# A change to a kernel

A Trainium2 kernel in Tile for eight cores. Each change is traced through the code before it is run; then its result is given, and at the end why.

## The inputs

From the reference program:

~~~python
D_MODEL = 2048
BATCH = 1
SEQ = 512
DEPTH = 1
N_MIXERS = 4
N_HEADS = 16
HEAD_DIM = D_MODEL // N_HEADS
MLA_HEADS = 16
MLA_Q_LORA = 512
MLA_KV_LORA = 512
MLA_NOPE = 128
MLA_ROPE = 64
MLA_V = 128
ROPE_THETA = 10000.0
HGRN_EXPAND = 128
HGRN_HEADS = D_MODEL // HGRN_EXPAND
HGRN_KDIM = HGRN_EXPAND
HGRN_VDIM = D_MODEL // HGRN_HEADS
HGRN_CHUNK = 64
Q_BLOCK = 128
MOBA_BLOCK = 256
MOBA_TOPK = 3
MOBA_Q_CHUNK = 16
D_FF = 4 * D_MODEL
ALPHA = float((2 * DEPTH) ** 0.25)
BETA = float((8 * DEPTH) ** -0.25)
LN_EPS = 1e-5
RMS_EPS = 1e-6
N_MLA_LAYERS = len(range(0, DEPTH, N_MIXERS))
N_HGRN_LAYERS = len(range(1, DEPTH, N_MIXERS))
N_SB_LAYERS = len(range(2, DEPTH, N_MIXERS))
N_MOBA_LAYERS = len(range(3, DEPTH, N_MIXERS))
kernel_name = "hybrid_mla_hgrn2_stickbreak_moba_deepnorm"
F32 = jnp.float32
_drawn_inputs = setup_float32
def setup_float32(seed: int = 0) -> dict:
    key = jax.random.key(0)
    ks = jax.random.split(key, 20)
    def dense(k, shape, fan_in, scale=1.0):
        return jax.random.normal(k, shape, F32) * (scale * fan_in ** -0.5)
    def gain(k, shape):
        return 1.0 + 0.05 * jax.random.normal(k, shape, F32)
    D = D_MODEL
    mla_in_w = MLA_Q_LORA + MLA_KV_LORA + MLA_ROPE
    return {
        "x": jax.random.normal(ks[0], (BATCH, SEQ, D), F32),
        "mla_w_in": dense(ks[1], (N_MLA_LAYERS, D, mla_in_w), D),
        "mla_q_norm": gain(ks[2], (N_MLA_LAYERS, MLA_Q_LORA)),
        "mla_kv_norm": gain(ks[3], (N_MLA_LAYERS, MLA_KV_LORA)),
        "mla_w_uq": dense(ks[4], (N_MLA_LAYERS, MLA_Q_LORA, MLA_HEADS * (MLA_NOPE + MLA_ROPE)), MLA_Q_LORA),
        "mla_w_ukv": dense(ks[5], (N_MLA_LAYERS, MLA_KV_LORA, MLA_HEADS * (MLA_NOPE + MLA_V)), MLA_KV_LORA),
        "mla_w_o": dense(ks[6], (N_MLA_LAYERS, MLA_HEADS * MLA_V, D), MLA_HEADS * MLA_V, BETA),
        "hgrn_w_in": dense(ks[7], (N_HGRN_LAYERS, D, 4 * D), D),
        "hgrn_lb_logits": 0.1 * jax.random.normal(ks[8], (DEPTH, D), F32),
        "hgrn_o_norm": gain(ks[9], (N_HGRN_LAYERS, D)),
        "hgrn_w_o": dense(ks[10], (N_HGRN_LAYERS, D, D), D, BETA),
        "sb_w_in": dense(ks[11], (N_SB_LAYERS, D, 3 * D), D),
        "sb_w_o": dense(ks[12], (N_SB_LAYERS, D, D), D, BETA),
        "moba_w_in": dense(ks[13], (N_MOBA_LAYERS, D, 3 * D), D),
        "moba_w_o": dense(ks[14], (N_MOBA_LAYERS, D, D), D, BETA),
        "ln_g": gain(ks[15], (DEPTH, 2, D)),
        "ln_b": 0.02 * jax.random.normal(ks[16], (DEPTH, 2, D), F32),
        "mlp_w1": dense(ks[17], (DEPTH, D, D_FF), D),
        "mlp_w2": dense(ks[18], (DEPTH, D_FF, D), D_FF, BETA),
    }
def setup_float32(seed=0):
    import zlib
    import numpy as np
    out = dict(_drawn_inputs(seed))
    spreads = {}
    factors = {'mla_q_norm': 8.0, 'mla_kv_norm': 8.0}
    for name, (base, spread) in spreads.items():
        noise = np.random.default_rng([zlib.crc32(name.encode()), seed]).standard_normal(out[name].shape)
        drawn = base * np.exp(spread * noise) if base else spread * noise
        out[name] = __import__('jax').numpy.asarray(drawn.astype(out[name].dtype))
    for name, factor in factors.items():
        out[name] = (out[name] * factor).astype(out[name].dtype)
    return out
def setup_inputs():
    return {k: jnp.asarray(v).astype(jnp.bfloat16) for k, v in setup_float32(0).items()}
~~~

## The kernel

This version passes the check below.

~~~python
from functools import partial
import ml_dtypes
import numpy as np
import concourse.bass as bass
from concourse import mybir
BF = mybir.dt.bfloat16
F32 = mybir.dt.float32
F16 = mybir.dt.float16
ACT = mybir.ActivationFunctionType
ALU = mybir.AluOpType
AX = mybir.AxisListType
ET = mybir.EngineType
G8 = [list(range(8))]
ALPHA = float(2 ** 0.25)
LN_EPS = 1e-5
RMS_EPS = 1e-6
SCALE = float(192 ** -0.5)
CORES = ("core_a", "core_b", "hbm")
def input_shard_spec():
    return {
        "x": (None, "core_a", None),
        "mla_w_uq": (None, None, CORES),
        "mla_w_ukv": (None, None, CORES),
        "mla_w_o": (None, None, CORES),
        "mlp_w1": (None, None, CORES),
        "mlp_w2": (None, CORES, None),
    }
def rope_tables():
    inv = 1.0 / (10000.0 ** (np.arange(0, 64, 2, dtype=np.float32) / np.float32(64)))
    ang = np.arange(512, dtype=np.float32)[:, None] * inv[None, :].astype(np.float32)
    c, s = np.cos(ang).T, np.sin(ang).T
    return c, s
def kernel(tc, ins, outs):
    nc = tc.nc
    out = outs[0]
    x = ins["x"]
    nc.scalar.preload_act_table_set("natural_log_exp_and_others")
    with (
        tc.sbuf_pool(name="w", bufs=1) as wp,
        tc.sbuf_pool(name="t", bufs=2) as tp,
        tc.psum_pool(name="ps", bufs=8) as pp,
    ):
        def bank(dt=F32, n=512):
            return pp.tile([128, n], dt, name="bank", tag="bank")
        def sb(shape, dt, name, tag=None):
            return wp.tile(shape, dt, name=name, **({"tag": tag} if tag else {}))
        pid = nc.sync.partition_id()
        pid_dve = nc.vector.partition_id()
        quarter = pid % 4
        pr = np.arange(128)
        bf = ml_dtypes.bfloat16
        blk_np = ((pr[:, None] // 8 % 8 == pr[None, :] // 8 % 8) / 2048.0).astype(np.float32)
        sel8_np = (pr[None, :] % 8 == np.arange(8)[:, None]).astype(bf)
        rc, rs = rope_tables()
        tab_np = np.stack([rc, rs], 1).astype(np.float16)
        sign = np.where(pr // 32 % 2 == 0, 1.0, -1.0)
        rep_np = np.stack([np.eye(32)[:, pr % 32], np.eye(32)[:, pr % 32] * sign], 1).astype(np.float16)
        ones = sb([128, 128], BF, "ones")
        junk = sb([128, 512], BF, "junk")
        nc.vector.memset(junk[:], 0.0)
        nc.vector.memset(ones[:], 1.0)
        ident = sb([128, 128], BF, "ident")
        permq = sb([128, 128], BF, "permq")
        iv, pv = (a[:].rearrange("p (a s j) -> p a s j", a=2, s=2) for a in (ident, permq))
        maskU = sb([128, 2, 128], BF, "maskU")
        maskV = sb([128, 64], BF, "maskV")
        xs = [sb([128, 2048], BF, f"x{t}", f"yb{t}") for t in range(2)]
        win = sb([128, 16, 256], BF, "win", "hid")
        wrope = sb([128, 16, 16], BF, "wrope")
        w_in = ins["mla_w_in"][0].rearrange("(k p) c -> p k c", p=128)
        tabd = nc.inline_tensor(tab_np)
        for g in range(2):
            for t in range(2):
                nc.sync.dma_start(out=xs[t][:, g * 1024:g * 1024 + 1024], in_=x[0, t * 128:(t + 1) * 128, g * 1024:g * 1024 + 1024])
        for k, n in ((0, 4), (4, 4), (8, 4), (12, 2), (14, 2)):
            nc.sync.dma_start(out=win[:, k:k + n, :], in_=w_in[:, k:k + n, bass.ds(quarter * 256, 256)])
        vec = sb([40, 128], BF, "vec")
        vecO = sb([2, 128], BF, "vecO")
        rows = lambda a: a.rearrange("(k p) -> k p", p=128)
        wuq = sb([128, 4, 384], BF, "wuq", "wuq")
        nc.sync.dma_start(out=wrope[:], in_=w_in[:, :, bass.ds(quarter * 16 + 1024, 16)])
        nc.sync.dma_start(out=wuq[:], in_=ins["mla_w_uq"][0].rearrange("(k p) c -> p k c", p=128))
        tab32 = sb([32, 2, 512], F16, "tab32", "obuf")
        nc.sync.dma_start(out=tab32[:], in_=tabd[:])
        ktab = sb([128, 2, 2, 64], F16, "ktab", "rowsT")
        wkv = sb([128, 4, 512], BF, "wkv", "wkv")
        nc.sync.dma_start(out=vecO[:], in_=rows(ins["ln_g"][0, 0])[bass.ds(pid * 2, 2), :])
        def const(shape, dt, name, arr, tag=None):
            t = sb(shape, dt, name, tag)
            d = nc.inline_tensor(arr, name=name + "_d")
            nc.gpsimd.dma_start(out=t[:], in_=d[:])
            return t
        epsr = sb([128, 1], F32, "epsr")
        nc.vector.memset(epsr[:], RMS_EPS)
        epsl = sb([128, 1], F32, "epsl")
        nc.vector.memset(epsl[:], LN_EPS)
        big = sb([128, 4 * 2048], BF, "big")
        ag1 = [big[:, i * 2048:(i + 1) * 2048].bitcast(F16).rearrange("p (r f) -> p r f", r=8) for i in range(2)]
        krw = big[:, 4096:4352].bitcast(F16).rearrange("p (r f) -> p r f", r=8)
        xcT = sb([128, 2, 512], BF, "xcT")
        oT = [[sb([128, 8, 256], BF, f"oT{H}{h}") for h in range(2)] for H in range(2)]
        zTx = [sb([128, 8, 258], BF, f"zT0{c}") for c in range(2)]
        zT = [[a[:, :, 0:256] for a in zTx], [a[:] for a in oT[0]]]
        ob = [zT[t // 2][t % 2] for t in range(4)]
        rq = sb([128, 8, 2], F32, "rq")
        rx = [sb([128, 8, 4], F32, f"rx{H}") for H in range(2)]
        nN = oT[1][0][:, 0:4, :]
        shared = [big[:], xcT[:], rq[:]] + [b[:] for q in oT for b in q] + [a for a in zT[0]] + [b[:] for b in rx]
        wo = sb([128, 16, 256], BF, "wo")
        w1 = sb([128, 16, 1024], BF, "w1")
        w2 = sb([128, 8, 2048], BF, "w2")
        wor = ins["mla_w_o"][0].rearrange("(k p) c -> p k c", p=128)
        w1r = ins["mlp_w1"][0].rearrange("(k p) c -> p k c", p=128)
        w2r = ins["mlp_w2"][0].rearrange("(k p) c -> p k c", p=128)
        with (
            tc.collective(replica_groups=G8, shared_outs=shared, sems=40) as cc,
            tc.manual_schedule(engines={ET.PE, ET.Activation, ET.DVE, ET.Pool, ET.SP}),
        ):
            S = iter(cc.sems)
            def send(dst, src, how, **kw):
                s = next(S)
                inc = cc.remote_dma_broadcast_einops(dst, src, remote_sem=s, **how, **kw)
                return lambda: cc.wait_inc(s, inc, acquire=[dst])
            def sends(pairs, how, **kw):
                s = next(S)
                inc = sum(cc.remote_dma_broadcast_einops(d, a, remote_sem=s, **how, **kw) for d, a in pairs)
                return lambda: cc.wait_inc(s, inc, acquire=[d for d, a in pairs])
            AG = {"repeat": "R p f -> S p R f"}
            arrive = {}
            def gate(dst, src):
                nc.vector.tensor_copy(dst, src)
            nc.gpsimd.affine_select(out=ident[:], in_=ones[:], compare_op=ALU.is_equal, fill=0.0, base=0, pattern=[[-1, 128]], channel_multiplier=1)
            nc.gpsimd.dma_start(out=vec[0:4, :], in_=rows(ins["mla_q_norm"][0]))
            nc.gpsimd.dma_start(out=vec[4:8, :], in_=rows(ins["mla_kv_norm"][0]))
            nc.gpsimd.dma_start(out=vec[8:24, :], in_=rows(ins["ln_g"][0, 0]))
            nc.gpsimd.dma_start(out=vec[24:40, :], in_=rows(ins["ln_b"][0, 0]))
            for p in (slice(0, 64), slice(64, 128)):
                nc.gpsimd.affine_select(out=maskU[p], in_=ones[p, 0:1].unsqueeze(2).to_broadcast([64, 2, 128]), compare_op=ALU.is_ge, fill=0.0, base=-1, pattern=[[64, 2], [-1, 128]], channel_multiplier=1)
                nc.gpsimd.affine_select(out=maskV[p], in_=junk[p, 0:64], compare_op=ALU.is_ge, fill=-1e30, base=-1, pattern=[[-1, 64]], channel_multiplier=1)
            for i in range(2):
                nc.gpsimd.tensor_copy(pv[:, :, i], iv[:, :, 1 - i])
            krz = sb([128, 2, 512], F16, "krz")
            nc.gpsimd.memset(krz[:], 0.0)
            sel8 = const([8, 128], BF, "sel8", sel8_np)
            gbs = sb([8, 4, 256], BF, "gbs")
            for i, n in enumerate(("ln_g", "ln_b")):
                nc.gpsimd.dma_start(out=gbs[:, i::2, :], in_=ins[n][0].rearrange("i (b f) -> b i f", b=8))
            rep = const([32, 2, 128], F16, "rep", rep_np)
            def warm(n):
                b = bank()
                for i in range(n):
                    nc.tensor.matmul(b[:], ones[:, 0:128], junk[:], start=True, stop=True)
            warm(4)
            gbx = sb([128, 4, 256], BF, "gbx")
            def gains2():
                for i in range(2):
                    b = bank()
                    nc.tensor.matmul(b[:], sel8[:], gbs[:, 2 * i:2 * i + 2, :].rearrange("p i f -> p (i f)"), start=True, stop=True)
                    nc.scalar.activation(gbx[:, 2 * i:2 * i + 2, :].rearrange("p i f -> p (i f)"), b[:], ACT.Copy, scale=ALPHA if i == 0 else 1.0)
            xT = sb([128, 16, 256], BF, "xT", "xT2")
            for g in range(2):
                for t in range(2):
                    for lo, copy in ((8 * g, nc.vector.tensor_copy), (8 * g + 4, nc.scalar.copy)):
                        b = bank(BF, 1024)
                        for i in range(4):
                            nc.tensor.transpose(b[:, i * 128:(i + 1) * 128], xs[t][:, (lo + i) * 128:(lo + i + 1) * 128], ident[:])
                        copy(xT[:, lo:lo + 4, t * 128:(t + 1) * 128], b[:, 0:512].rearrange("p (k c) -> p k c", k=4))
            xo = sb([128, 16, 64], BF, "xo", "xo")
            nc.vector.tensor_copy(xo[:], xT[:, :, bass.ds((pid_dve % 4) * 64, 64)])
            p1 = sb([128, 2, 256], F16, "p1", "p1")
            gown = sb([128, 2], F32, "gown")
            sq = sb([128, 2, 256], BF, "sq", "sq")
            hps = [bank(), bank()]
            def mm1(c, ks):
                for k in ks:
                    nc.tensor.matmul(hps[c][:, 0:256], win[:, k, c * 128:(c + 1) * 128], xT[:, k, :], start=k == 0, stop=k == 15)
            def send_h(c):
                nc.scalar.activation(p1[:, c, :], hps[c][:, 0:256], ACT.Copy, scale=gown[:, c:c + 1])
                arrive["ag1", c] = send(ag1[c], p1[:, c, :], AG)
                nc.scalar.activation(sq[:, c, :], hps[c][:, 0:256], ACT.Square)
            mm1(0, range(0, 4))
            mm1(1, range(0, 4))
            mm1(0, range(4, 8))
            mm1(1, range(4, 6))
            bt = bank(BF, 1024)
            nc.tensor.transpose(bt[:, 0:40], vec[:], ident[0:40, 0:40])
            gv = sb([128, 42], F32, "gv")
            nc.vector.tensor_copy(gv[:, 0:40], bt[:, 0:40])
            nc.vector.tensor_copy(gown[:], gv[:, bass.ds((pid_dve % 4) * 2, 2)])
            for c in range(2):
                nc.vector.tensor_copy(zTx[c][:, :, 256:258].rearrange("p k i -> p i k"), gv[:, 8:40].rearrange("p (i k c) -> p c i k", i=2, c=2)[:, c])
            mm1(0, range(8, 12))
            mm1(0, range(12, 16))
            send_h(0)
            mm1(1, range(6, 16))
            send_h(1)
            b = bank()
            for t in range(2):
                for k in range(16):
                    nc.tensor.matmul(b[:, t * 16:(t + 1) * 16], xT[:, k, t * 128:(t + 1) * 128], wrope[:, k, :], start=k == 0, stop=k == 15)
            krp = sb([128, 32], F16, "krp")
            nc.vector.tensor_copy(krp[:], b[:, 0:32])
            arrive["kr"] = send(krw, krp[:], AG)
            b = bank()
            for t in range(2):
                for c in range(2):
                    nc.tensor.matmul(b[:, t:t + 1], sq[:, c, t * 128:(t + 1) * 128], ones[:, 0:1], start=c == 0, stop=c == 1)
            ssq = sb([128, 2], F32, "ssq")
            nc.vector.tensor_copy(ssq[:], b[:, 0:2])
            arrive["ssq"] = send(rq[:], ssq[:], AG)
            for i in range(2):
                nc.gpsimd.tensor_copy(wkv[:, i, 0:1], junk[:, 0:1])
                nc.sync.dma_start(out=wkv[:, i::2, :], in_=ins["mla_w_ukv"][0].rearrange("(k p) c -> p k c", p=128)[:, i::2, :])
            wq4 = wuq[:].rearrange("p k (h c) -> p k h c", h=2)
            wqr = sb([128, 4, 2, 64], BF, "wqr")
            nc.vector.tensor_copy(wqr[:], wq4[:, :, :, 128:192])
            tab = sb([128, 2, 512], F16, "tab", "tab")
            tb = []
            for i in range(2):
                tb.append(bank())
                nc.tensor.matmul(tb[i][:], rep[:, i, :], tab32[:, i, :], start=True, stop=True)
            bk = bank()
            for H in range(2):
                for t in range(2):
                    for i in range(2):
                        o = H * 64 + t * 32 + i * 128
                        nc.tensor.matmul(bk[:, o:o + 32], tab32[:, i, H * 256 + t * 128:H * 256 + t * 128 + 128], ident[0:32, 0:32], start=True, stop=True)
            for H in range(2):
                nc.vector.tensor_copy(ktab[:, :, H, :].rearrange("p i (q t j) -> p i t q j", q=2, t=2),
                                      bk[:, 0:256].rearrange("p (i h t q j) -> p i h t q j", i=2, h=2, t=2, q=2)[:, :, H])
            nc.scalar.copy(tab[:, 0, :], tb[0][:])
            nc.vector.tensor_copy(tab[:, 1, :], tb[1][:])
            gains2()
            def load_w1(ch, i):
                sl = (slice(None), slice(8 * i, 8 * i + 8), slice(ch * 512, ch * 512 + 512))
                nc.sync.dma_start(out=w1[sl], in_=w1r[sl])
            nc.gpsimd.tensor_copy(wo[:, 0, 0:1], junk[:, 0:1])
            for i in range(2):
                nc.sync.dma_start(out=wo[:, 8 * i:8 * i + 8, :], in_=wor[:, 8 * i:8 * i + 8, :])
            bt = bank(BF, 1024)
            nc.tensor.transpose(bt[:, 0:2], vecO[:], ident[0:2, 0:2])
            nc.vector.tensor_copy(gv[:, 40:42], bt[:, 0:2])
            lora = lambda br, k, H: ag1[k % 2][:, H * 4 + br * 2 + k // 2, 0:256]
            qn = sb([128, 2, 512], F16, "qn")
            kn = sb([128, 2, 512], F16, "kn")
            qr = sb([128, 512], F16, "qr")
            vv = sb([128, 4, 256], F16, "vv")
            rst = sb([128, 2, 2, 2], F32, "rst")
            rsq = sb([128, 2, 2], F32, "rsq")
            cols = lambda H: slice(H * 256, H * 256 + 256)
            def token_scales():
                s8 = tp.tile([128, 4, 2], F32, name="s8")
                nc.vector.tensor_tensor(s8[:], rq[:, 0:8:2, :], rq[:, 1:8:2, :], ALU.add)
                nc.scalar.activation(s8[:], s8[:], ACT.Ln, bias=epsr[:], scale=1.0 / 512)
                nc.scalar.activation(rst[:].rearrange("p a b t -> p (a b) t"), s8[:], ACT.Exp, scale=-0.5)
            banks = {}
            def group(key, lhs, rhs, ks):
                if key not in banks:
                    banks[key] = bank()
                for k in ks:
                    nc.tensor.matmul(banks[key][:, 0:256], lhs(k), rhs(k), start=k == 0, stop=k == 3)
            every = (0, 2, 1, 3)
            def q_nope(H, ks=every):
                for h in range(2):
                    group(("qn", H, h), lambda k: wuq[:, k, h * 192:h * 192 + 128], lambda k: lora(0, k, H), ks)
            def q_nope2(H):
                for h in range(2):
                    nc.scalar.copy(qn[:, h, cols(H)], banks["qn", H, h][:, 0:256])
            def q_rope(H, ks=every):
                group(("qr", H), lambda k: wqr[:, k], lambda k: lora(0, k, H), ks)
            def q_rope2(H):
                b = banks["qr", H]
                t1 = tp.tile([128, 256], F32, name="tq0", bufs=1)
                t2 = tp.tile([128, 256], F16, name="tq1", bufs=1)
                nc.vector.tensor_tensor(t2[:], b[:, 0:256], tab[:, 1, cols(H)], ALU.mult)
                nc.vector.tensor_tensor(t1[:], b[:, 0:256], tab[:, 0, cols(H)], ALU.mult)
                banks["tq", H] = t1, t2
            def q_rope3(H):
                t1, t2 = banks["tq", H]
                b = bank()
                nc.tensor.matmul(b[:, 0:256], permq[:], t2[:], start=True, stop=True)
                nc.vector.tensor_tensor(qr[:, cols(H)], b[:, 0:256], t1[:], ALU.add)
            rks = {}
            dgk = {}
            def k_scale(H, eng):
                for t in range(2):
                    dgk[H, t] = tp.tile([128, 128], F16, name="dgk", bufs=4)
                    eng.tensor_scalar(dgk[H, t][:], ident[:], rst[:, H, 1, t:t + 1], None, ALU.mult)
            def k_scale2(H):
                b = bank()
                for t in range(2):
                    nc.tensor.matmul(b[:, t * 128:(t + 1) * 128], ones[:], dgk[H, t][:], start=True, stop=True)
                rks[H] = tp.tile([128, 256], F32, name="rk")
                nc.scalar.copy(rks[H][:], b[:, 0:256])
            def k_nope(H, ks=every, hs=range(2)):
                for h in hs:
                    group(("kn", H, h), lambda k: wkv[:, k, h * 256:h * 256 + 128], lambda k: lora(1, k, H), ks)
            def k_nope2(H):
                for h in range(2):
                    nc.vector.tensor_tensor(kn[:, h, cols(H)], banks["kn", H, h][:, 0:256], rks[H][:], ALU.mult)
            rot = {}
            def k_rope(H, eng):
                raw = krw[:, H * 4:H * 4 + 4, :].rearrange("p q c -> p (q c)")
                if H == 0:
                    rot["t"] = sb([128, 2, 2, 64], F32, "kt", "sq")
                    rot["r"] = sb([128, 2, 2, 2, 64], F16, "rot", "p1")
                t = rot["t"]
                raw = raw.rearrange("p (s c) -> p s c", s=2)
                for i in range(2):
                    eng.tensor_tensor(t[:, i], raw, ktab[:, i, H:H + 1, :].to_broadcast([128, 2, 64]), ALU.mult)
                rot[H] = rot["r"][:, H]
                v = lambda a: a.rearrange("p (q t j) -> p t q j", q=2, t=2)
                for i, op in enumerate((ALU.subtract, ALU.add)):
                    for h in range(2):
                        o = rot[H][:, :, h, i * 32:i * 32 + 32].rearrange("p t (q j) -> p t q j", q=2)
                        eng.tensor_tensor(o, v(t[:, 0, i]), v(t[:, 1, 1 - i]), op)
            def k_rope2(H):
                b = bank()
                for t in range(2):
                    nc.tensor.matmul(b[:, t * 128:(t + 1) * 128], rot[H][:, t].rearrange("p h c -> p (h c)"), ident[:], start=True, stop=True)
                for h in range(2):
                    p = slice(h * 64, h * 64 + 64)
                    nc.scalar.copy(krz[p, h, cols(H)], b[p, 0:256])
            def values(H, ts=range(2), ks=range(4)):
                for t in ts:
                    if 0 in ks:
                        banks["vv", H, t] = bank()
                    b = banks["vv", H, t]
                    for k in ks:
                        nc.tensor.matmul(b[:, 0:256], lora(1, k, H)[:, t * 128:(t + 1) * 128],
                                         wkv[:, k, :].rearrange("p (h s c) -> p s h c", h=2, s=2)[:, 1], start=k == 0, stop=k == 3)
                    if 3 in ks:
                        nc.scalar.activation(vv[:, H * 2 + t, :], b[:, 0:256], ACT.Copy, scale=rst[:, H, 1, t:t + 1])
            obuf = sb([128, 2, 2, 256], BF, "obuf", "obuf")
            po = {}
            att = {}
            def att1_pairs(ts, order):
                bs = {}
                for h in range(2):
                    for t in ts:
                        n = (t + 1) * 128
                        b = bs[h, t] = bank()
                        nc.tensor.matmul(b[:, 0:n], qn[:, h, t * 128:n], kn[:, h, 0:n], start=True, stop=False)
                for t in ts:
                    n = (t + 1) * 128
                    for h in range(2):
                        p = slice(h * 64, h * 64 + 64)
                        nc.tensor.matmul(bs[h, t][:, 0:n], qr[p, t * 128:n], krz[p, h, 0:n], start=False, stop=False)
                    for i in range(2):
                        for h in range(2):
                            p = slice(h * 64, h * 64 + 64)
                            m = slice(t * 128 + i * 64, t * 128 + i * 64 + 64)
                            nc.tensor.matmul(bs[h, t][:, m], maskU[p, i, :], maskV[p, :], start=False, stop=i == 1)
                for h, t in order:
                    soft(bs[h, t], h, t)
            def soft(b, h, t):
                n = (t + 1) * 128
                H = t // 2
                nm = tp.tile([128, 1], F32, name="nm", bufs=3)
                nc.vector.reduce_max(nm[:], b[:, 0:n], AX.X, negate=True)
                nms = tp.tile([128, 1], F32, name="nms", bufs=3)
                r = rsq[:, H, t % 2:t % 2 + 1]
                nc.vector.tensor_tensor(nms[:], nm[:], r, ALU.mult)
                P = tp.tile([128, 512], F16, name="P", bufs=4)
                l = tp.tile([128, 1], F32, name="l", bufs=4)
                nc.scalar.activation(P[:, 0:n], b[:, 0:n], ACT.Exp, bias=nms[:], scale=r, accum_out=l[:])
                att[h, t] = P, l
            def att_d(h, t):
                P, l = att[h, t]
                rl = tp.tile([128, 1], F32, name="rl", bufs=4)
                nc.vector.reciprocal(rl[:], l[:])
                dg = tp.tile([128, 128], F16, name="dg", bufs=4)
                nc.vector.tensor_scalar(dg[:], ident[:], rl[:], None, ALU.mult)
                att[h, t] = P, dg
            def att2(h, ts, copy):
                b = bank()
                n = 0
                for t in ts:
                    P, dg = att[h, t]
                    for k in range(t + 1):
                        nc.tensor.matmul(b[:, n:n + 128], P[:, k * 128:(k + 1) * 128], dg[:], start=True, stop=True)
                        n += 128
                PT = tp.tile([128, 512], F16, name="PT", bufs=4)
                copy(PT[:, 0:n], b[:, 0:n])
                n = 0
                for t in ts:
                    att[h, t] = PT[:, n:n + (t + 1) * 128]
                    n += (t + 1) * 128
            def att3(h, t):
                PT = att[h, t]
                H = t // 2
                if t % 2 == 0:
                    po[H, h] = bank()
                o = po[H, h][:, (t % 2) * 128:(t % 2) * 128 + 128]
                for k in range(t + 1):
                    nc.tensor.matmul(o, vv[:, k, h * 128:(h + 1) * 128], PT[:, k * 128:(k + 1) * 128], start=k == 0, stop=k == t)
                if t % 2 == 1:
                    nc.scalar.copy(obuf[:, H, h, :], po[H, h][:, 0:256])
                    arrive["o", H, h] = send(oT[H][h][:], obuf[:, H, h, :], AG)
            py = {}
            xg = sb([128, 2, 512], F32, "xg")
            def residual1():
                arrive["xc"]()
                for c in range(2):
                    nc.vector.tensor_scalar(xg[:, c, :], xcT[:, c, :], gv[:, 40 + c:41 + c], ALPHA, ALU.mult, ALU.mult)
            def proj(H, h):
                for c in range(2):
                    if h == 0:
                        py[H, c] = bank()
                    for R in range(8):
                        nc.tensor.matmul(py[H, c][:, 0:256], wo[:, 2 * R + h, c * 128:(c + 1) * 128], oT[H][h][:, R, :],
                                         start=h == 0 and R == 0, stop=h == 1 and R == 7)
            zz = sb([128, 4, 2, 512], BF, "zz", "zz")
            zg, z, zs, nn = zz[:, 0], zz[:, 1], zz[:, 2], zz[:, 3].rearrange("p c f -> p (c f)").rearrange("p (t f) -> p t f", t=4)
            st = sb([128, 2, 4], F32, "st")
            def resid(H, cs=range(2)):
                cols = slice(H * 256, H * 256 + 256)
                for c in cs:
                    nc.vector.scalar_tensor_tensor(zg[:, c, cols], py[H, c][:, 0:256], gv[:, 40 + c:41 + c], xg[:, c, cols], ALU.mult, ALU.add)
                    arrive["z", H, c] = send(zT[H][c], zg[:, c, cols], AG)
            def resid2(H):
                cols = slice(H * 256, H * 256 + 256)
                for c in range(2):
                    nc.vector.scalar_tensor_tensor(z[:, c, cols], xcT[:, c, cols], ALPHA, py[H, c][:, 0:256], ALU.mult, ALU.add)
                    nc.scalar.activation(zs[:, c, cols], z[:, c, cols], ACT.Square)
            def stats(H):
                b = bank()
                for t in range(2):
                    m = slice(H * 256 + t * 128, H * 256 + t * 128 + 128)
                    for i, src in enumerate((z, zs)):
                        for c in range(2):
                            nc.tensor.matmul(b[:, t * 2 + i:t * 2 + i + 1], src[:, c, m], ones[:, 0:1], start=c == 0, stop=c == 1)
                nc.vector.tensor_copy(st[:, H, :], b[:, 0:4])
                arrive["st", H] = send(rx[H][:], st[:, H, :], AG)
            mr = sb([128, 2, 2, 4], F32, "mr")
            msB = sb([128, 2, 2, 256], F16, "msB", "tab")
            dgm = sb([128, 2, 2, 128], F16, "dgm", "rowsT")
            def stats2(H):
                arrive["st", H]()
                s4 = tp.tile([128, 2, 2], F32, name="s4")
                nc.vector.tensor_reduce(s4[:].rearrange("p a b -> p (a b)"), rx[H][:].rearrange("p r f -> p f r"), AX.X, ALU.add)
                mean = mr[:, H, :, 0]
                nc.vector.tensor_scalar(mean, s4[:, :, 0], 1.0 / 2048, None, ALU.mult)
                m2 = tp.tile([128, 2], F32, name="m2")
                nc.vector.tensor_tensor(m2[:], mean, mean, ALU.mult)
                var = tp.tile([128, 2], F32, name="var")
                nc.vector.scalar_tensor_tensor(var[:], s4[:, :, 1], 1.0 / 2048, m2[:], ALU.mult, ALU.subtract)
                lv = tp.tile([128, 2], F32, name="lv")
                nc.scalar.activation(lv[:], var[:], ACT.Ln, bias=epsl[:])
                nc.scalar.activation(mr[:, H, :, 3], lv[:], ACT.Exp, scale=0.5)
                nc.scalar.activation(mr[:, H, :, 1], lv[:], ACT.Exp, scale=-0.5)
                nc.scalar.activation(mr[:, H, :, 2], lv[:], ACT.Exp, scale=-1.0)
                for i in range(2):
                    for t in range(2):
                        nc.vector.tensor_scalar(dgm[:, i, t, :], ident[:], mr[:, H, t, 3 * i:3 * i + 1], 2.0 * i - 1.0, ALU.mult, ALU.mult)
            def stats3(H):
                b = bank()
                for i in range(2):
                    for t in range(2):
                        nc.tensor.matmul(b[:, i * 256 + t * 128:i * 256 + t * 128 + 128], ones[:], dgm[:, i, t, :], start=True, stop=True)
                nc.scalar.copy(msB[:, H].rearrange("p i c -> p (i c)"), b[:])
            cs = sb([128, 8, 2], F32, "cs")
            hid = sb([128, 8, 512], BF, "hid", "hid")
            pm = {}
            def up(H, g, c, Rs=range(8), hook=None):
                fs = range(4 * g, 4 * g + 4)
                n = 258 if H == 0 else 256
                src = zTx[c] if H == 0 else zT[1][c]
                if c == 0:
                    if Rs[0] == 0:
                        for f in fs:
                            pm[H, f] = bank()
                    for R in Rs:
                        for f in fs:
                            nc.tensor.matmul(pm[H, f][:, 0:n], w1[:, 2 * R, f * 128:(f + 1) * 128], src[:, R, :], start=R == 0, stop=False)
                    return
                for f in fs:
                    for R in range(8):
                        nc.tensor.matmul(pm[H, f][:, 0:n], w1[:, 2 * R + 1, f * 128:(f + 1) * 128], src[:, R, :], start=False, stop=R == 7)
                    if H == 0:
                        nc.vector.tensor_copy(cs[:, f, :], pm[H, f][:, 256:258])
                    if hook and f < fs[2]:
                        continue
                    if hook and f == fs[2]:
                        hook()
                        finish(H, f - 2)
                        finish(H, f - 1)
                    finish(H, f)
            def finish(H, f):
                t1 = tp.tile([128, 256], F32, name="t1")
                nc.vector.scalar_tensor_tensor(t1[:], msB[:, H, 0, :], cs[:, f, 0:1], pm[H, f][:, 0:256], ALU.mult, ALU.add)
                t2 = tp.tile([128, 256], BF, name="t2")
                nc.vector.scalar_tensor_tensor(t2[:], msB[:, H, 1, :], cs[:, f, 1:2], t1[:], ALU.mult, ALU.add)
                rl = tp.tile([128, 256], BF, name="relu", bufs=2)
                nc.scalar.activation(rl[:], t2[:], ACT.Relu)
                nc.gpsimd.tensor_tensor(hid[:, f, H * 256:H * 256 + 256], rl[:], rl[:], ALU.mult)
            def normed(H):
                for t in range(2):
                    b = bank(BF, 1024)
                    for c in range(2):
                        nc.tensor.transpose(b[:, c * 128:(c + 1) * 128], z[:, c, H * 256 + t * 128:H * 256 + t * 128 + 128], ident[:])
                    nc.vector.tensor_scalar(nn[:, H * 2 + t, :], b[:, 0:256], mr[:, H, t, 0:1], mr[:, H, t, 1:2], ALU.subtract, ALU.mult)
            ah = sb([128, 4, 256], BF, "ah", "xo")
            ah3, nN3 = (a[:, 3, :].rearrange("p (u f) -> p u f", u=2) for a in (ah, nN))
            gb3 = sb([128, 4, 128], BF, "gb3", "sq")
            def residual2():
                ws = [send(nN[:, 0:3, :], nn[:, 0:3, :], {"rearrange": "R (S j) t f -> S (j R) t f"}),
                      sends([(nN3[h * 64:h * 64 + 64, u, :], nn[u * 64:u * 64 + 64, 3, h * 128:h * 128 + 128]) for u in range(2) for h in range(2)],
                            {"rearrange": "R (S j) f -> S (j R) f"})]
                for w in ws:
                    w()
                for dst, src, n, gb in ((ah[:, 0:3, :], nN[:, 0:3, :], 3, gbx), (ah3, nN3, 2, gb3)):
                    bc = lambda i: gb[:, i:i + 1, :].to_broadcast(list(dst.shape))
                    nc.vector.tensor_tensor(dst, src, bc(0), ALU.mult)
                    nc.vector.tensor_tensor(dst, dst, bc(1), ALU.add)
            ybs = {}
            rbh = [[big[:, t * 2048 + hf * 1024:t * 2048 + hf * 1024 + 1024].rearrange("p (r f) -> p r f", r=8) for hf in range(2)] for t in range(4)]
            w2v = w2[:].rearrange("p k (b s f) -> p k s b f", b=8, s=2)
            w2q = w2[:].rearrange("p k (b s q f) -> p k s q b f", b=8, s=2, q=2)
            how = {"rearrange": "R (S j) (b f) -> S (j b) R f"}
            def down(t, after={}):
                yb = sb([128, 2, 1024], BF, f"yb{t}", ("yb0", "yb1", "xT2")[t])
                s = mr[:, t // 2, t % 2, 2:3]
                for c in range(4):
                    hf, bh = c // 2, c % 2
                    b = bank()
                    for f in range(8):
                        for g in after.get((c, f), ()):
                            g()
                        nc.tensor.matmul(b[:], hid[:, f, t * 128:(t + 1) * 128], w2v[:, f, hf, bh * 4:bh * 4 + 4, :], start=f == 0, stop=f == 7)
                    o = yb[:, hf, bh * 512:(bh + 1) * 512]
                    if bh:
                        nc.scalar.activation(o, b[:], ACT.Copy, scale=s)
                        arrive["y", t, hf] = send(rbh[t][hf], yb[:, hf, :], how, sizes={"b": 8})
                    else:
                        nc.vector.tensor_scalar(o, b[:], s, None, ALU.mult)
            rs3 = sb([128, 2], F32, "rs3")
            rb3 = [[big[:, 6144 + i * 512:6656 + i * 512].rearrange("p (r f) -> p r f", r=8) for i in (2 * u, 2 * u + 1)] for u in range(2)]
            def scales3():
                for u in range(2):
                    for h in range(2):
                        nc.vector.tensor_copy(rs3[h * 64:h * 64 + 64, u:u + 1], mr[u * 64:u * 64 + 64, 1, 1, 2:3])
            def down3(after={}):
                yb = sb([128, 2, 2, 512], BF, "yb3", "yb0")
                for c in range(4):
                    u, q = c // 2, c % 2
                    lo = 0
                    for i, n in enumerate((4, 2, 2) if c == 3 else (8,)):
                        b = bank()
                        for f in range(8):
                            for g in after.get((c, i, f), ()):
                                g()
                            for h in range(2):
                                nc.tensor.matmul(b[h * 64:h * 64 + 64, 0:n * 64], hid[:, f, 384 + u * 64:448 + u * 64], w2q[:, f, h, q, lo:lo + n, :], start=f == 0, stop=f == 7)
                        nc.scalar.activation(yb[:, u, q, lo * 64:(lo + n) * 64], b[:, 0:n * 64], ACT.Copy, scale=rs3[:, u:u + 1])
                        lo += n
                    arrive["y3", u, q] = sends([(rb3[u][q][h * 64:h * 64 + 64], yb[h * 64:h * 64 + 64, u, q, :]) for h in range(2)], how, sizes={"b": 8})
                    if u == 1:
                        out_send(2, q)
            fin = {}
            sqj = sb([128, 128], BF, "sqj")
            def norm2a(t, i):
                arrive["y", t, i]()
                if i == 0:
                    fin[t] = tp.tile([128, 256], F32, name="z2"), tp.tile([128, 3, 2], F32, name="s6")
                z2, s6 = fin[t]
                n = slice(i * 128, i * 128 + 128)
                nc.vector.tensor_reduce(z2[:, n], rbh[t][i].rearrange("p r f -> p f r"), AX.X, ALU.add)
                nc.vector.scalar_tensor_tensor(z2[:, n], ah[:, t, n], 1.0, z2[:, n], ALU.mult, ALU.add, accum_out=s6[:, i, 0:1])
                nc.scalar.activation(sqj[:], z2[:, n], ACT.Square, accum_out=s6[:, i, 1:2])
                if i == 1:
                    h6 = tp.tile([128, 2, 2], BF, name="h6")
                    nc.vector.tensor_tensor(s6[:, 2, :], s6[:, 0, :], s6[:, 1, :], ALU.add)
                    nc.vector.tensor_copy(h6[:, 0, :], s6[:, 2, :])
                    nc.vector.tensor_tensor(h6[:, 1, :], s6[:, 2, :], h6[:, 0, :], ALU.subtract)
                    fin[t] = z2, h6
            def norm3a(u, q):
                arrive["y3", u, q]()
                if q == 0:
                    fin[3 + u] = tp.tile([128, 256], F32, name="z2"), tp.tile([128, 3, 2], F32, name="s6")
                z2, s6 = fin[3 + u]
                n = slice(q * 64, q * 64 + 64)
                zq, aq, sj = z2[:, n], ah3[:, u, n], sqj[:, n]
                if u == 0:
                    nc.vector.tensor_reduce(zq, rb3[u][q].rearrange("p r f -> p f r"), AX.X, ALU.add)
                    nc.vector.scalar_tensor_tensor(zq, aq, 1.0, zq, ALU.mult, ALU.add, accum_out=s6[:, q, 0:1])
                    nc.vector.scalar_tensor_tensor(sj, zq, 1.0, zq, ALU.mult, ALU.mult, accum_out=s6[:, q, 1:2])
                else:
                    b = bank()[:, 0:64]
                    for R in range(8):
                        nc.tensor.matmul(b, ident[:], rb3[u][q][:, R, :], start=R == 0, stop=False)
                    nc.tensor.matmul(b, ident[:], aq, start=False, stop=True)
                    nc.vector.tensor_scalar(zq, b, 0.0, None, ALU.add, ALU.add, accum_out=s6[:, q, 0:1])
                    if q == 0:
                        nc.scalar.activation(sj, b, ACT.Square, accum_out=s6[:, q, 1:2])
                    else:
                        nc.vector.scalar_tensor_tensor(sj, zq, 1.0, zq, ALU.mult, ALU.mult, accum_out=s6[:, q, 1:2])
            cuts = ((0, 128), (0, 128), (0, 64, 128), (0, 64), (0, 32, 64))
            parts = [[slice(a, b) for a, b in zip(c, c[1:])] for c in cuts]
            ofs = {}
            land = lambda t: ob[3][64 * (t - 3):64 * (t - 2)] if t > 2 else ob[t]
            def out_send(t, i):
                p = parts[t][i]
                if t < 3:
                    arrive["out", t, i] = send(land(t)[p], ofs[t][p], AG)
                else:
                    arrive["out", t, i] = sends([(land(t)[p][:, :, h * 128:h * 128 + 128], ofs[t][h * 64 + p.start:h * 64 + p.stop, 0:128]) for h in range(2)], AG)
            def norm2b(t):
                z2, s6 = fin[t]
                n = slice(0, 256 if t < 3 else 128)
                sums, gb = (blkb, gbx) if t < 3 else (blk, gb3)
                ms = bank()
                for p in ((slice(0, 64), slice(64, 128)) if t == 2 else (slice(0, 128),)):
                    for i in range(2):
                        nc.tensor.matmul(ms[p, 0:2], sums[:, p], s6[:, i, :], start=i == 0, stop=i == 1)
                nv = tp.tile([128, 1], F32, name="nv")
                nc.vector.tensor_scalar(nv[:], ms[:, 0:1], ms[:, 0:1], ms[:, 1:2], ALU.mult, ALU.subtract)
                lv = tp.tile([128, 1], F32, name="lv2")
                nc.scalar.activation(lv[:], nv[:], ACT.Ln, bias=epsl[:], scale=-1.0)
                nc.vector.scalar_tensor_tensor(z2[:, n], z2[:, n], ms[:, 0:1], gb[:, 2, :], ALU.subtract, ALU.mult)
                rstd = tp.tile([128, 1], F32, name="rstd")
                nc.scalar.activation(rstd[:], lv[:], ACT.Exp, scale=-0.5)
                of = tp.tile([128, 256], BF, name="of")
                nc.vector.scalar_tensor_tensor(of[:, n], z2[:, n], rstd[:], gb[:, 3, :], ALU.mult, ALU.add)
                ofs[t] = of
                if t != 2:
                    for i in range(len(parts[t])):
                        out_send(t, i)
            def store(t):
                lo, n = (t * 128, 128) if t < 3 else (192 + t * 64, 64)
                dst = out[0, lo:lo + n, :].rearrange("(r j) (b f) -> (j b) r f", r=8, b=8)
                for i, p in enumerate(parts[t]):
                    arrive["out", t, i]()
                    nc.sync.dma_start(out=dst[p], in_=land(t)[p])
            A = [(0, 0), (0, 1), (1, 0), (1, 1)]
            B = [(0, 2), (1, 2), (0, 3), (1, 3)]
            act, dve = nc.scalar.copy, nc.vector.tensor_copy
            even, odd = (0, 2), (1, 3)
            arrive["ag1", 0]()
            q_nope(0, even)
            q_rope(0, even)
            arrive["kr"]()
            k_rope(0, nc.gpsimd)
            arrive["ssq"]()
            token_scales()
            arrive["ag1", 1]()
            q_rope(0, odd)
            q_rope2(0)
            k_scale(0, nc.vector)
            nc.vector.tensor_scalar(rsq[:], rst[:, :, 0, :], SCALE, None, ALU.mult)
            q_nope(0, odd)
            q_nope2(0)
            q_rope3(0)
            k_scale2(0)
            k_nope(0, even)
            k_nope(0, odd, (0,))
            k_rope2(0)
            k_nope(0, odd, (1,))
            k_nope2(0)
            arrive["xc"] = send(xcT[:], xo[:], {"rearrange": "R p (S c) m -> S p c (R m)"})
            nc.gpsimd.tensor_copy(w1[:, 0, 0:1], junk[:, 0:1])
            load_w1(0, 0)
            k_rope(1, nc.gpsimd)
            k_scale(1, nc.gpsimd)
            blk = const([128, 128], F32, "blk", blk_np)
            blkb = sb([128, 128], BF, "blkb")
            att1_pairs((0, 1), A)
            values(0, (0,))
            values(0, (1,))
            k_scale2(1)
            k_rope2(1)
            q_rope(1)
            att_d(*A[0])
            att_d(*A[1])
            q_rope2(1)
            att_d(*A[2])
            att_d(*A[3])
            q_nope(1)
            q_rope3(1)
            att2(0, (0, 1), act)
            k_nope(1, even, (0,))
            att2(1, (0, 1), dve)
            k_nope(1, odd, (0,))
            q_nope2(1)
            att3(*A[0])
            att3(*A[1])
            k_nope(1, every, (1,))
            k_nope2(1)
            att3(*A[2])
            att3(*A[3])
            gate(w1[:, 8, 0:1], obuf[:, 0, 1, 0:1])
            load_w1(0, 1)
            residual1()
            att1_pairs((2, 3), B)
            values(1, (0,), (0, 1))
            arrive["o", 0, 0]()
            proj(0, 0)
            arrive["o", 0, 1]()
            proj(0, 1)
            att_d(*B[0])
            resid(0, (0,))
            att_d(*B[1])
            att_d(*B[2])
            resid(0, (1,))
            gate(w1[:, 0, 512:513], zg[:, 1, 255:256])
            load_w1(1, 0)
            att_d(*B[3])
            att2(0, (2,), act)
            att2(1, (2,), dve)
            values(1, (0,), (2, 3))
            values(1, (1,))
            att2(0, (3,), act)
            att2(1, (3,), dve)
            resid2(0)
            att3(*B[0])
            arrive["z", 0, 0]()
            up(0, 0, 0, range(0, 3))
            att3(*B[2])
            stats(0)
            att3(*B[1])
            att3(*B[3])
            gate(w1[:, 8, 512:513], obuf[:, 1, 1, 0:1])
            load_w1(1, 1)
            up(0, 0, 0, range(3, 8))
            stats2(0)
            arrive["z", 0, 1]()
            up(0, 0, 1, hook=partial(stats3, 0))
            arrive["o", 1, 0]()
            arrive["o", 1, 1]()
            proj(1, 0)
            proj(1, 1)
            resid(1)
            resid2(1)
            up(0, 1, 0, range(0, 5))
            stats(1)
            gate(w2[:, 0, 0:1], st[:, 1, 0:1])
            for i in range(4):
                nc.sync.dma_start(out=w2[:, 2 * i:2 * i + 2, :], in_=w2r[:, 2 * i:2 * i + 2, :])
            up(0, 1, 0, range(5, 8))
            stats2(1)
            up(0, 1, 1, hook=partial(stats3, 1))
            arrive["z", 1, 0]()
            up(1, 0, 0)
            nc.vector.memset(blkb[:], 0.0)
            for h in range(2):
                p = slice(h * 64, h * 64 + 64)
                nc.vector.tensor_copy(blkb[p, p], blk[p, p])
                nc.vector.tensor_copy(gb3[p], gbx[p, :, h * 128:h * 128 + 128])
            normed(0)
            normed(1)
            residual2()
            arrive["z", 1, 1]()
            up(1, 0, 1)
            up(1, 1, 0)
            up(1, 1, 1)
            down(0)
            scales3()
            hooks = lambda t: {(0, 4): (partial(norm2a, t, 0),), (1, 2): (partial(norm2a, t, 1),), (2, 6): (partial(norm2b, t), partial(store, t))}
            for t in range(2):
                down(t + 1, hooks(t))
            down3({
                (0, 0, 4): (partial(norm2a, 2, 0),),
                (1, 0, 2): (partial(norm2a, 2, 1),),
                (2, 0, 0): (partial(norm3a, 0, 0),),
                (2, 0, 6): (partial(norm2b, 2),),
                (3, 0, 1): (partial(norm3a, 0, 1),),
            })
            norm2b(3)
            norm3a(1, 0)
            store(2)
            norm3a(1, 1)
            store(3)
            norm2b(4)
            store(4)
~~~

## The check

Each version is built for the chip and then run in the instruction-level simulator with its race detector on. The run must end, and the outputs must be finite and agree with the reference within bounds. A version can fail by a data race, a semaphore race, a deadlock, NaN or inf, wrong values, a read of memory that it has not written, or a refusal by the build. The simulator fills memory that was never written with NaN and refuses most reads of bytes that still belong to an earlier tile. Tile gives a tile its slot at its first write; tiles of one tag take their slots in the order in which the code first writes them, while other ready work may be reordered; a deadlock over slots is found when the kernel is built.

## Change 1, to the kernel above

~~~diff
--- before.py
+++ after.py
@@ -62,6 +62,7 @@
         ident = sb([128, 128], BF, "ident")
         permq = sb([128, 128], BF, "permq")
         iv, pv = (a[:].rearrange("p (a s j) -> p a s j", a=2, s=2) for a in (ident, permq))
+        mask = sb([128, 128], BF, "mask")
         maskU = sb([128, 2, 128], BF, "maskU")
         maskV = sb([128, 64], BF, "maskV")
         xs = [sb([128, 2048], BF, f"x{t}", f"yb{t}") for t in range(2)]
@@ -134,6 +135,7 @@
             nc.gpsimd.dma_start(out=vec[4:8, :], in_=rows(ins["mla_kv_norm"][0]))
             nc.gpsimd.dma_start(out=vec[8:24, :], in_=rows(ins["ln_g"][0, 0]))
             nc.gpsimd.dma_start(out=vec[24:40, :], in_=rows(ins["ln_b"][0, 0]))
+            nc.gpsimd.affine_select(out=mask[:], in_=junk[:, 0:128], compare_op=ALU.is_ge, fill=-1e30, base=0, pattern=[[-1, 128]], channel_multiplier=1)
             for p in (slice(0, 64), slice(64, 128)):
                 nc.gpsimd.affine_select(out=maskU[p], in_=ones[p, 0:1].unsqueeze(2).to_broadcast([64, 2, 128]), compare_op=ALU.is_ge, fill=0.0, base=-1, pattern=[[64, 2], [-1, 128]], channel_multiplier=1)
                 nc.gpsimd.affine_select(out=maskV[p], in_=junk[p, 0:64], compare_op=ALU.is_ge, fill=-1e30, base=-1, pattern=[[-1, 64]], channel_multiplier=1)
@@ -334,6 +336,13 @@
             obuf = sb([128, 2, 2, 256], BF, "obuf", "obuf")
             po = {}
             att = {}
+            def att1(h, t):
+                n = (t + 1) * 128
+                b = bank()
+                nc.tensor.matmul(b[:, 0:n], qn[:, h, t * 128:n], kn[:, h, 0:n], start=True, stop=False)
+                nc.tensor.matmul(b[:, t * 128:n], ident[:], mask[:], start=False, stop=False)
+                nc.tensor.matmul(b[:, 0:n], qr[:, t * 128:n], krz[:, h, 0:n], start=False, stop=True)
+                soft(b, h, t)
             def att1_pairs(ts, order):
                 bs = {}
                 for h in range(2):
@@ -664,7 +673,8 @@
             k_scale(1, nc.gpsimd)
             blk = const([128, 128], F32, "blk", blk_np)
             blkb = sb([128, 128], BF, "blkb")
-            att1_pairs((0, 1), A)
+            for a in A:
+                att1(*a)
             values(0, (0,))
             values(0, (1,))
             k_scale2(1)
~~~

### Trace

1. The diff, hunk by hunk.
 - A new bf16 tile `mask` [128, 128] in pool `w`, its own tag, 256 B per partition.
 - One added Pool `affine_select`, `junk[:, 0:128]` to `mask`.
 - A new function `att1(h, t)`: one `bank()`, three matmuls reading `qn`, `kn`, `ident`, `mask`, `qr`, `krz`, then `soft`.
 - `att1_pairs((0, 1), A)` becomes four `att1` calls: (0,0), (0,1), (1,0), (1,1). `att1_pairs((2, 3), B)` stays. No semaphore changes.

2. Space. Do 256 B still fit? Per tag, in bytes, slots rounded up to 32.
 - Pool `w`: ones to maskV 2432; yb0, yb1 8192; hid 8192; wrope, vec, vecO 1024; wuq 3072; obuf 2048; rowsT 1024; wkv 4096; running 30080.
 - epsr, epsl 64; big 16384; xcT 2048; oT 16384; zT0 8256; rq, rx 320; wo 8192; w1, w2 65536; running 147264.
 - krz 2048; sel8 256; gbs 2048; rep 512; gbx 2048; xT2 8192; xo 2048; p1, sq 2048; gown, gv, krp, ssq 320; wqr 1024; tab 2048; running 169856.
 - qn, kn 4096; qr 1024; vv 2048; rst, rsq 64; xg 4096; zz 8192; st, mr, cs, rs3 192; sqj, blk, blkb 1024; total 190592.
 - Pool `t`: tq0, tq1 1536; dgk 1024; rk 2048; P 4096; dg 1024; PT 4096; t1 2048; t2 1024; relu 1024; z2 2048; of 1024; small tiles 1088; total 22080.
 - Before: 212672. After: 212928. The Trainium skill (SBUF) gives 224 KiB less 16 KiB of scratch, about 208 KiB, or 212992. The sum fits with 64 B left. Any reservation by the builder is not printed, so this is the thinnest margin, but the printed lines do not exceed it.

3. `mask` contents. `base=0, pattern=[[-1, 128]], channel_multiplier=1` with `is_ge` keeps `junk` (0) where p - j >= 0 and fills -1e30 elsewhere. At p=0 only j=0 is open; at p=63, j=0..63; at p=127 all. That is causal with the diagonal open. `nc.vector.memset(junk[:], 0.0)` precedes it. Pool reads and writes SBUF only, and the fill matches the bf16 range.

4. Same mask as the replaced product? `maskU[r,i,c]` is 1 where r - 1 + 64i - c >= 0, and `maskV[r,j]` is -1e30 where j >= r. The product blocks key 64i + j exactly when it exceeds c. The value was a multiple of -1e30 and is now -1e30 once; both give exp of 0.

5. Shapes and flags. t=0: n=128, all three matmuls write columns 0:128. t=1: n=256; the first writes 0:256 from `qn[:, h, 128:256]` and `kn[:, h, 0:256]`, the mask writes 128:256, the third 0:256. Each output fits one 2 KiB bank. The first has `start=True` over every column later used, and the others accumulate, as the Trainium skill's PSUM page asks; no other group opens in that bank. The operands are fp16 pairs or bf16 pairs, and sums are fp32. `ident` as stationary gives `ident.T @ mask`, which is `mask`.

6. Does the full-height rope product mix heads? `qr` rows are h*64 + c, since `wqr[:, k]` lays out two heads of 64. `krz[:, 0, 0:n]` is read on all 128 partitions, while `k_rope2(0)` writes only `krz[p, h, cols(H)]`, p the 64 rows of head h. Who writes the other 64? `nc.gpsimd.memset(krz[:], 0.0)` covers the whole tile earlier, and no later line writes those halves. The other head contributes finite times 0. The contraction is right, and nothing unwritten is read.

7. Ordering of these reads. `k_rope2(0)`, `q_rope3(0)`, `q_nope2(0)` and `k_nope2(0)` all stand before the first `att1`; Tile derives the waits from the tile accesses. `k_rope2(1)` later writes columns 256:512 only, which A never reads.

8. PSUM slots. Old code wrote four banks and then ran four `soft`; new code writes a bank, then its `soft`. Both take four banks in turn out of 8. The previous users (`qn`, `qr`, `kn`, rope banks) have their readers traced earlier, so a wait for a slot points backwards only. `soft` uses `P` and `l` with 4 buffers, filled by four calls before `att_d`; `nm`, `nms` with 3 are freed by their own Activation and DVE readers. No cycle appears.

9. `soft` reads `b[:, 0:n]`, whose last writer is the `stop=True` matmul. `rsq` is written earlier on DVE. `att[h, t]` keys are the four `A` keys, in the order the old call took them, so `att_d` and `att2` see the same values.

10. Weighing: the riskiest new access is the full-height read of `krz`, closed by `nc.gpsimd.memset(krz[:], 0.0)`. The remaining doubt is space, 64 B inside the limit by the sum. No race, stall or wrong value follows from any step, so a pass is forecast, with refusal for space the runner-up.

Verdict before the run: it passes the check (chance of passing: 83 in 100).

### Result

The version was refused by the build.

~~~text
ValueError: Not enough space for pool "t" with 21.5625 kb per partition, max_allocated=0 in MemoryType.SB. There was 21.46875 kb per partition left
Pool allocated at kernel.py:49
~~~

## Trying a fix

Pool "t" needs 21.5625 kb, which is 22080 B, but only 21.46875 kb, or 21984 B, was left: 96 B short. Step 2's sums for the pools match: "w" takes 190592 B before the change and 190848 B with `mask = sb([128, 128], BF, "mask")`, whose own tag costs 256 B. Adding 21984 B gives 212832 B for the two pools, 160 B below the 212992 B assumed. What holds those 160 B is not printed. The old total, 212672 B, fits; 212928 B does not. A repair has to free at least 96 B and keep the full causal mask. The "zz" slot of 8192 B is idle until `resid(0, (0,))`, after the last `att1` reads `mask`, so it can hold both; no buffer has to shrink.

~~~diff
--- before.py
+++ after.py
@@ -63,5 +63,5 @@
         permq = sb([128, 128], BF, "permq")
         iv, pv = (a[:].rearrange("p (a s j) -> p a s j", a=2, s=2) for a in (ident, permq))
-        mask = sb([128, 128], BF, "mask")
+        mask = sb([128, 128], BF, "mask", "zz")
         maskU = sb([128, 2, 128], BF, "maskU")
         maskV = sb([128, 64], BF, "maskV")
~~~

The two pools return to 212672 B, the total that built before, 160 B under the inferred limit. The new risk is a slot wait: the first write of `zg` waits for the last matmul reading `mask`. That matmul stands earlier on TensorE and depends on nothing in `zz`, so no cycle arises. Declaring `zz` before the last `att1` call resembles `ah` sharing "xo". The full-height `krz` reads are covered by its memset. A fault hidden by the refusal remains possible but unlikely. Chance of passing: 92 in 100.

The patched version passed the check.

The run confirms that the 256 B slot for `mask` was what pushed the total 96 B over, and that sharing "zz" builds and passes; the patched version was not run on a chip. The patch cures the refusal and keeps every `att1` call. The first write of `zg` now has to follow the last read of `mask`, but that matmul already stands on TensorE before those of `proj(0, 1)`, whose result the write needs. Another place to mend is `blkb`, also 256 B and first written after the last read of `mask`.

## Why change 1 failed

The rule that decides the case is that the slots of all SBUF pools open at the same time must fit together in what the builder leaves of each SBUF partition, and a tile with a new tag and no `offset=` adds at least a whole slot even when its life overlaps little else. The Trainium skill's SBUF page gives the chip's share as about 208 KiB, an approximate figure. Before the change these lines were protected only by having no such slot, since `maskU` and `maskV` served every pair.

On a chip. The build refuses this version, so no program exists and nothing reaches a chip.

The trace in hindsight. Step 2 went wrong in its limit, not in its sums. It counted the total as fitting with "64 B left", although it noted that a reservation by the builder is not printed. The skill page says "≈208 KiB usable", and an approximate figure cannot certify a margin of 64 B.

The printed code showed 256 B being added to a kernel already within 320 B of that figure. That should have made refusal a leading outcome, instead of a runner-up behind 83 for a pass. The exact size of the reservation could not be read from the kernel's lines.

The refusal tested none of steps 3 to 9, on the mask, the rope product, the flags and the ordering. The patched version runs the same `att1` lines and passes, which bears out their forecast of right values and no race.

To carry over. When a change adds bytes to an SBUF pool, by a new tag, a larger slot or more buffers, and the byte total over all SBUF pools open at the same time lies within a few hundred bytes of the approximate 208 KiB, treat the limit as uncertain by at least that much. Check whether a new tile can share a slot with one whose life does not overlap.
